# A change to a kernel

A Trainium2 kernel in Tile. Each change is traced through the code before it is run; then its result is given, and at the end why.

## The inputs

From the reference program:

~~~python
D_MODEL = 1024
BATCH = 1
SEQ = 1024
DEPTH = 1
D_MIX = D_MODEL
POOL_WIDTH = D_MIX // 4
POOL_WINDOWS = (2, 4, 8, 16)
N_POOL_GROUPS = len(POOL_WINDOWS)
POOL_GROUP_DIM = POOL_WIDTH // N_POOL_GROUPS
SSD_WIDTH = D_MIX - POOL_WIDTH
SSD_HEAD_DIM = 64
SSD_HEADS = SSD_WIDTH // SSD_HEAD_DIM
SSD_GROUPS = 4
SSD_HEADS_PER_GROUP = SSD_HEADS // SSD_GROUPS
SSD_STATE = 128
SSD_CONV = 4
SSD_CHUNK = 128
SSD_CONV_DIM = SSD_WIDTH + 2 * SSD_GROUPS * SSD_STATE
IN_PROJ_DIM = POOL_WIDTH + SSD_WIDTH + SSD_CONV_DIM + SSD_HEADS
N_EXPERT_GROUPS = 4
EXPERTS_PER_GROUP = 8
N_EXPERTS = N_EXPERT_GROUPS * EXPERTS_PER_GROUP
TOP_K = 2
EXPERT_FF = 512
MOE_BLOCK = 128
NORM_EPS = 1e-6
N_MIXERS = 4
HEAD_DIM = 64
N_Q_HEADS = D_MODEL // HEAD_DIM
N_KV_HEADS = 4
GQA_GROUP = N_Q_HEADS // N_KV_HEADS
ATTN_Q_DIM = N_Q_HEADS * HEAD_DIM
ATTN_KV_DIM = N_KV_HEADS * HEAD_DIM
ATTN_IN_DIM = ATTN_Q_DIM + 2 * ATTN_KV_DIM
SWA_WINDOW = 128
SWA_BLOCK = 128
MOBA_BLOCK = 256
def setup_inputs(seed=0):
    out = dict(first_inputs(seed))
    for name, value in second_inputs(seed + 1).items():
        if name != "x":
            out[name + "_2"] = value
    return out
def setup_inputs(seed=0):
    import zlib
    import numpy as np
    out = dict(_drawn_inputs(seed))
    spreads = {}
    factors = {'b_group': 6.06,
     'b_router': 4.984,
     'norm_mix_2': 5.799,
     'norm_ffn_2': 4.076,
     'swa_sinks_2': 31.464}
    for name, (base, spread) in spreads.items():
        noise = np.random.default_rng([zlib.crc32(name.encode()), seed]).standard_normal(out[name].shape)
        drawn = base * np.exp(spread * noise) if base else spread * noise
        out[name] = __import__('jax').numpy.asarray(drawn.astype(out[name].dtype))
    for name, factor in factors.items():
        out[name] = (out[name] * factor).astype(out[name].dtype)
    return out
~~~

## The kernel

This version passes the check below. Parts that the changes do not touch are left out, as marked.

~~~python
# ... lines 1 to 3 stand in the diff
import concourse.bass as bass
import concourse.tile as _tile
from concourse import mybir
from concourse.masks import make_identity
F32 = mybir.dt.float32
F32R = mybir.dt.float32r
BF16 = mybir.dt.bfloat16
I32 = mybir.dt.int32
U32 = mybir.dt.uint32
AF = mybir.ActivationFunctionType
ALU = mybir.AluOpType
AX = mybir.AxisListType
T = 1024
D = 1024
NT = 8
KC = 8
P = 128
EPS = 1e-6
def _view(ap, offset, dims):
    return bass.AP(tensor=ap.tensor, offset=ap.offset + offset, ap=dims)
class _Halves:
    def __init__(self, k, slots):
        self.k, self.slots, self.tiles = k, slots, {}
    def __call__(self, k, h):
        i = 4 * h + k // 2
        if i not in self.tiles:
            self.tiles[i] = self.k.S(self.slots[i], [P, 2, 512], F32R)
        return self.tiles[i][:, k % 2]
    def of(self, k, t):
        return self(k, t // 4)[:, (t % 4) * P:(t % 4 + 1) * P]
class _K:
    def __init__(self, es, nc, tc, I, out, dump=None, stop=99):
        self.nc, self.tc, self.I, self.out = nc, tc, I, out
# ... lines 37 to 40 left out
        self.slab = ent(tc.tile_pool(name="slab", bufs=1))
        self.small = ent(tc.tile_pool(name="small", bufs=2))
        self.psum = ent(tc.tile_pool(name="psum", bufs=1, space=bass.MemoryType.PSUM))
        self.acc_i = 0
    def S(self, i, shape=(P, 1024), dt=F32):
        return self.slab.tile(list(shape), dt, name=f"s{i}")
    def C(self, name, shape, dt=F32):
        return self.const.tile(list(shape), dt, name=name)
    def W(self, name, shape, dt=F32, bufs=None):
        if name == "hraw":
            bufs = 3
        return self.small.tile(list(shape), dt, name=name, bufs=bufs)
    def W1(self, name, shape, dt=F32):
        return self.small.tile(list(shape), dt, name=name, bufs=1)
    def bank(self, tag, shape=(P, 512), dt=F32):
        return self.psum.tile(list(shape), dt, name=tag)
    def acc(self, shape=(P, 512)):
        t = self.bank(f"a{self.acc_i % 3}", shape)
        self.acc_i += 1
        return t
    def constants(self):
        nc, I = self.nc, self.I
        cr = self.S(31, [8, P])
        nc.sync.dma_start(cr, I["c"].rearrange("a (b p) -> (a b) p", p=P))
        self.ident = self.C("ident", [P, P])
        make_identity(nc, self.ident)
        pc = self.bank("t0")
        nc.tensor.transpose(pc[:, :8], cr, self.ident[:8, :8])
        self.cs = self.C("cs", [P, 8])
        nc.scalar.activation(self.cs, pc[:, :8], AF.Silu)
        self.ones = self.C("ones", [P, P])
        nc.vector.memset(self.ones, 1.0)
        self.mhalf = self.C("mhalf", [P, 1])
# ... lines 74 to 76 left out
        self.tri = self.C("tri", [P, P])
        nc.vector.tensor_scalar(self.tri, jp, 0.0, None, op0=ALU.is_ge)
        st = self.S(11, [P, P])
        st2 = self.S(12, [P, P])
        rows = lambda name, n: I[name].flatten_outer_dims().rearrange("a (b p) -> (a b) p", p=P) \
            if len(I[name].shape) > 1 else I[name].rearrange("(b p) -> b p", p=P)
# ... lines 83 to 85 left out
        for name, n in (("b_ada", 48), ("conv_w", 56), ("conv_b", 14)):
            q.append((st[r:r + n], rows(name, n)))
# ... lines 88 to 91 left out
        for name, n in (("ssd_norm_w", 6), ("pool_scale", 2), ("final_norm_w", 8),
                        ("norm_mix_2", 8), ("norm_ffn_2", 8)):
            q.append((st2[r:r + n], rows(name, n)))
# ... lines 95 to 97 left out
        self.vec_rows = (st, n1, st2, n2)
        self.dtb = self.C("dtb", [P, 12])
        self.sel = self.C("sel", [P, 12])
        nc.vector.tensor_reduce(self.sel, self.ident.rearrange("p (g c) -> p c g", g=4)[:, 0:12], axis=AX.X, op=ALU.add)
        self.wdt = self.S(22, [P, KC, 32])
        nc.gpsimd.memset(self.wdt, 0.0)
        self.sums, self.rr = self.C("sums", [P, 8, 2]), self.C("rr", [P, 8])
        self.alog = self.C("alog", [P, 12])
        self.dsk = self.C("dsk", [P, 6])
        self.br = self.C("br", [P, 36])
        self.sink = self.C("sink", [P, 16])
        q.append((self.wdt[:, :, 0:12], I["w_in"].rearrange("a (k p) n -> (a p) k n", p=P)[:, :, 2816:2828]))
        q.append((self.dtb, _view(I["dt_bias"], 0, [[0, P], [1, 12]])))
        q.append((self.alog, _view(I["a_log"], 0, [[0, P], [1, 12]])))
        for h in range(2):
            q.append((self.dsk[64 * h:64 * h + 64], _view(I["d_skip"], h, [[0, 64], [2, 6]])))
        q.append((self.br[:, 0:4], _view(I["b_group"], 0, [[0, P], [1, 4]])))
        q.append((self.br[:, 4:36], _view(I["b_router"], 0, [[0, P], [1, 32]])))
        q.append((self.sink, _view(I["swa_sinks_2"], 0, [[0, P], [1, 16]])))
        self.little = q
    def vec_cols(self):
        nc = self.nc
        st, n1, st2, n2 = self.vec_rows
        pv = self.bank("t1")
        nc.tensor.transpose(pv[:, :n1], st[:n1], self.ident[:n1, :n1])
        nc.tensor.transpose(pv[:, 128:128 + n2], st2[:n2], self.ident[:n2, :n2])
        self.vc = self.C("vc", [P, 160])
        nc.vector.tensor_copy(self.vc[:, :n1], pv[:, :n1])
        nc.vector.tensor_copy(self.vc[:, 128:128 + n2], pv[:, 128:128 + n2])
        one = self.vcol("b_ada", 8, 8)
        nc.vector.tensor_scalar(one, one, 1.0, None, op0=ALU.add)
    def vcol(self, name, j, n=1):
        b, r = self.vecs[name]
        o = 128 * b + r + j
        return self.vc[:, o:o + n]
    def ada_first(self):
        nc, I = self.nc, self.I
        self.modc = self.C("modc", [P, 48])
        self.w_ada = I["w_ada"].rearrange("a (k p) n -> (a p) k n", p=P)
        acc = [self.S(42), self.S(41)]
        pm = self.bank("t0")
        ring = (31, 32, 33, 34, 35, 36, 37, 38, 39, 40)
        for part in range(2):
            for k in range(8):
                raw = self.S(ring[(8 * part + k) % 10])
                nc.sync.dma_start(raw, self.w_ada[:, k, part * 1024:(part + 1) * 1024])
                if k < 7 and self.little:
                    nc.sync.dma_start(*self.little.pop(0))
                c = self.cs[:, k:k + 1]
                if k == 0:
                    nc.vector.tensor_scalar(acc[part], raw, c, None, op0=ALU.mult)
                else:
                    nc.vector.scalar_tensor_tensor(acc[part], raw, c, acc[part], op0=ALU.mult, op1=ALU.add)
        self.vec_cols()
        for part in range(2):
            o = 8 * part
            for j in range(8):
                nc.tensor.matmul(pm[:, o + j:o + j + 1], acc[part][:, j * P:(j + 1) * P], self.ones[:, 0:1],
                                 start=True, stop=True)
            nc.vector.tensor_add(self.modc[:, o:o + 8], pm[:, o:o + 8], self.vcol("b_ada", o, 8))
    def ada_finish(self, acc, part):
        nc = self.nc
        n = len(acc)
# ... lines 161 to 189 left out
    def rstd(self, ss, out, n):
        self.nc.vector.tensor_scalar(out, ss, 1.0 / n, EPS, op0=ALU.mult, op1=ALU.add)
        self.nc.gpsimd.tensor_tensor(out, out, self.mhalf[:out.shape[0]].to_broadcast(list(out.shape)), op=ALU.pow)
    def h_transposed(self, xn, t0, scale, hi, lo, ks=range(KC)):
        nc = self.nc
        for k in ks:
            pt = self.acc()
            for i in range(4):
                nc.tensor.transpose(pt[:, i * P:(i + 1) * P], xn[i][:, k * P:(k + 1) * P], self.ident)
            a, b = hi(k, t0 // 4), lo(k, t0 // 4)
            nc.scalar.activation(a, pt, AF.Copy, scale=scale[:, k:k + 1])
            nc.vector.scalar_tensor_tensor(b, pt, scale[:, k:k + 1], a, op0=ALU.mult, op1=ALU.subtract)
# ... lines 202 to 204 left out
        raw = self.S(ring[0][i % len(ring[0])], [P, KC, m])
        self.nc.sync.dma_start(raw, w[:, :, col:col + m])
        return raw, m, ring[1][i % len(ring[1])], ring[2][i % len(ring[2])]
    def w_split(self, loaded):
        raw, m, h, l = loaded
        hi, lo = self.S(h, [P, KC, m], F32R), self.S(l, [P, KC, m], F32R)
# ... lines 211 to 213 left out
    def w_tile(self, w, col, m, ring):
        return self.w_split(self.w_load(w, col, m, ring))
# ... lines 216 to 218 left out
        ps = self.acc()
# ... lines 220 to 224 left out
    def proj_T(self, wt, m, hi, lo, evac):
        nc = self.nc
        wh, wl = wt
        ps = [self.acc(), self.acc()]
        for k in range(KC):
            for n, (a, b) in enumerate(((wh, hi), (wh, lo), (wl, hi))):
                for h in range(2):
                    nc.tensor.matmul(ps[h][:m], a[:, k, :], b(k, h),
                                     start=(k == 0 and n == 0), stop=(k == KC - 1 and n == 2))
        for h in range(2):
            evac(h, ps[h])
    def phase1(self):
        nc, I = self.nc, self.I
        self.wi = 0
        ring = ([16, 17], [18, 19], [20, 21])
        self.constants()
        self.ada_first()
        hi, lo = _Halves(self, (4, 5, 6, 7, 0, 1, 2, 3)), _Halves(self, (8, 9, 10, 11, 12, 13, 14, 15))
# ... lines 243 to 248 left out
        def weights(name):
            while name not in ready or order:
                done = name in ready
# ... lines 252 to 256 left out
        xt, xT, rs = [], [self.S(23 + k) for k in range(8)], {}
        dtT = self.S(36)
        E = mybir.EngineType
# ... lines 260 to 272 left out
        def norm(t):
            nc.scalar.activation(xt[t], xt[t], AF.Copy, scale=rs[t])
# ... lines 275 to 280 left out
        def put(h, k):
            raw, g = xT[k][:, h * 512:h * 512 + 512], 32 * (k % 4)
            nc.scalar.activation(raw, banks[h, k], AF.Identity, scale=sc1[:, k:k + 1], bias=sh1[:, k:k + 1])
            if k % 2 == 0 and h == 0:
                self.hold_act = nc.scalar.activation(hi(k, h), raw, AF.Copy)
            else:
                nc.vector.tensor_copy(hi(k, h), raw)
            self.hold = nc.vector.tensor_sub(lo(k, h), raw, hi(k, h))
            if k == 0:
                banks[h] = self.bank("t0")
            nc.tensor.matmul(banks[h][g:g + 32], self.wdt[:, k], raw, start=(k < 4), stop=(k >= 4))
            if k == 7:
                self.hold_act = nc.scalar.activation(dtT[:, h * 512:h * 512 + 512], banks[h], AF.Copy)
# ... lines 294 to 300 left out
        with self.tc.manual_schedule(engines={E.DVE, E.Activation, E.Pool}):
# ... lines 302 to 338 left out
        u2 = self.S(35, [P, 96])
# ... lines 340 to 360 left out
        pa = self.bank("t1")
# ... lines 362 to 383 left out
        self.ci = 0
# ... lines 385 to 387 left out
        def xbc(j):
            wt = ready.pop(j) if j < 2 else weights(j)
# ... lines 390 to 399 left out
            ci = cin[self.ci % 2]
# ... lines 401 to 403 left out
            def evac(h, ps):
                nc.scalar.activation(ci[:, 4 + h * 512:4 + (h + 1) * 512], ps, AF.Copy)
# ... lines 406 to 423 left out
        x4 = self.W1("x4", [P, 1024])
        def ssd(p, c):
            cs = slice(c * P, (c + 1) * P)
            hs = slice(6 * p, 6 * p + 6)
            pt = self.bank("t0")
# ... lines 429 to 494 left out
        def u_tile(j):
            wt = weights(f"u{j}")
# ... lines 497 to 502 left out
        def pool_windows(j):
            eng = nc.gpsimd
            src = uT[j]
            bufs = [self.S(33), self.S(34)]
            last = 2 * j + 1
            for lv in range(last + 1):
# ... lines 509 to 513 left out
                src = dst
# ... lines 515 to 523 left out
        def pool_map(j, h):
            ps = self.acc()
            sl = slice(h * 512, h * 512 + 512)
# ... lines 527 to 531 left out
        def gate(p, h):
            sl = slice(h * 512, h * 512 + 512)
# ... lines 534 to 536 left out
        def group_norm(p, h):
            sl = slice(h * 512, h * 512 + 512)
# ... lines 539 to 549 left out
            for jj in (0, 2, 1):
                j = 3 * p + jj
                ps = self.acc()
                for i in range(4):
                    src = rb[:, i, :] if jj == 1 else r2[:, i, jj // 2:jj // 2 + 1].to_broadcast([P, P])
# ... lines 555 to 557 left out
        def split_y(js, h):
            sl = slice(h * 512, h * 512 + 512)
# ... lines 560 to 594 left out
        ring = ([16, 17], [18, 19, 43], [20, 21, 44])
        self.wi = 0
# ... lines 597 to 643 left out
    def w_rows(self, src, half, k, raw_slot, hi_slot, lo_slot):
        nc = self.nc
        raw = self.S(raw_slot)
        nc.sync.dma_start(raw, src)
        hi = self.S(hi_slot, dt=F32R)
        lo = self.S(lo_slot, dt=F32R)
# ... lines 650 to 652 left out
    def out_weights(self, half, slots, raws):
        nc = self.nc
        w_out = self.I["w_out"].rearrange("a (k p) n -> (a p) k n", p=P)
        W = []
# ... lines 657 to 676 left out
    def phase2(self):
        nc, I = self.nc, self.I
        V = nc.vector
        def tile_half(t, half, W, g):
            sl = slice(half * 512, half * 512 + 512)
# ... lines 682 to 688 left out
        self.x1 = []
# ... lines 690 to 705 left out
        E = mybir.EngineType
# ... lines 707 to 714 left out
        with self.tc.manual_schedule(engines={E.DVE, E.Activation, E.Pool}):
# ... lines 716 to 744 left out
    def router_start(self):
        nc, I, tc = self.nc, self.I, self.tc
        V = nc.vector
        self.h2d = tc.dram_tile([T, D], F32, name="h2d")
# ... lines 749 to 763 left out
        self.A = A
# ... lines 765 to 776 left out
        E_ = 32
# ... lines 778 to 788 left out
        G = nc.gpsimd
        G.tensor_scalar(capt, i32, -3.0, 112.0, op0=ALU.mult, op1=ALU.add)
        G.tensor_scalar(capt, capt, 32.0, None, op0=ALU.max)
        for last, add in self.STEPS:
# ... lines 793 to 797 left out
        G.tensor_scalar(t_, baset, float(self.N3), None, op0=ALU.min)
        G.tensor_scalar(baset, baset, float(self.N2), None, op0=ALU.min)
        G.tensor_add(baset, baset, t_)
        G.tensor_add(baset, baset, i32)
        G.tensor_scalar(baset, baset, 128.0, None, op0=ALU.mult)
# ... lines 803 to 818 left out
        self.oh = A("oh", [P, 2, 8, 32])
# ... lines 820 to 824 left out
        V = nc.vector
# ... lines 826 to 873 left out
    def route(self, t0, t1):
        nc = self.nc
        V = nc.vector
        A = self.A
# ... lines 878 to 880 left out
        ts_ = slice(t0, t1)
        gl, el = self.lg[:, ts_, 0:4], self.lg[:, ts_, 4:36]
        oh, sb = self.oh, self.sb
# ... lines 884 to 917 left out
    def dispatch(self):
        nc = self.nc
        V = nc.vector
        A = self.A
# ... lines 922 to 924 left out
        oh = self.oh
        E_ = 32
# ... lines 927 to 929 left out
        junk = A("junk", [E_, 32])
# ... lines 931 to 937 left out
        key = A("key", [E_, 32])
        keyc, cntc, pos, cap, base, over, nov, shift = (col1(n) for n in (
            "keyc", "cntc", "pos", "cap", "base", "over", "nov", "shift"))
        V.scalar_tensor_tensor(key, cnt, 32.0, rio, op0=ALU.mult, op1=ALU.add)
# ... lines 942 to 959 left out
        V.scalar_tensor_tensor(shift, nov, 128.0, cap, op0=ALU.mult, op1=ALU.add)
# ... lines 961 to 966 left out
        at, ov = A("at", [P, 8, 32]), A("ov", [P, 8, 32])
        V.tensor_tensor(ov, rk, caprow, op=ALU.is_ge)
        V.tensor_tensor(at, rk, baserow, op=ALU.add)
# ... lines 970 to 977 left out
        V.tensor_tensor(ov, ov, shiftrow, op=ALU.mult)
        V.tensor_tensor(at, at, ov, op=ALU.add)
# ... lines 980 to 986 left out
        V.tensor_scalar(ri, ri, 127, None, op0=ALU.bitwise_and)
# ... lines 988 to 1003 left out
        pt = self.bank("a0")
# ... lines 1005 to 1015 left out
        V.tensor_scalar(tp, tf, float(T), ioc, op0=ALU.is_ge, op1=ALU.mult)
# ... lines 1017 to 1026 left out
        for i, (G, n) in enumerate(((2, self.N64), (4, self.N32))):
# ... lines 1028 to 1041 left out
        for i, (G, n) in enumerate(((2, self.N64), (4, self.N32))):
# ... lines 1043 to 1046 left out
    def gates(self):
        nc = self.nc
        V = nc.vector
        A = self.A
# ... lines 1051 to 1057 left out
        V.tensor_tensor(gs, gl, bc(gmx, 4), op=ALU.subtract)
        nc.scalar.activation(gs, gs, AF.Exp)
        pg = A("pg", [P, 8])
        V.tensor_reduce(pg, gs, axis=AX.X, op=ALU.add)
# ... lines 1062 to 1085 left out
        V.tensor_copy(self.gtp, parts_of(self.gt, self.bank("t0"))[:, 0:16])
# ... lines 1087 to 1094 left out
        for last, add in self.STEPS:
# ... lines 1096 to 1100 left out
    def phase4(self):
        nc, I = self.nc, self.I
        V = nc.vector
# ... lines 1104 to 1116 left out
        PAIRS = (("a0", "a1"), ("a2", "t0"), ("t1", "t2"))
# ... lines 1118 to 1125 left out
        def raw_weights(src, i=None):
# ... lines 1127 to 1130 left out
            load = nc.sync.dma_start(raw, src)
            if self.rawi == self.AHEAD + 1 and self.hold:
                self.tc.add_manual_dep(load.ins, self.hold.ins.name,
# ... lines 1134 to 1136 left out
        def weights(src):
# ... lines 1138 to 1141 left out
            lo = self.S(27 + i, dt=F32R)
# ... lines 1143 to 1173 left out
        def up(bs, wsrc, n=None):
            xs = [rows(b, min(P, n - P * i) if n else P) for i, b in enumerate(bs)]
            ps = [pair() for b in bs]
            for k in range(KC):
                wh, wl = weights(wsrc(k))
                s = slice((k % 4) * P, (k % 4 + 1) * P)
                for (xh, xl), pp in zip(xs, ps):
                    for n, (a, w) in enumerate(((xh, wh), (xh, wl), (xl, wh))):
                        for h in range(2):
                            nc.tensor.matmul(pp[h], a[:, k // 4, s], w[:, h * 512:(h + 1) * 512],
                                             start=(k == 0 and n == 0), stop=(k == 7 and n == 2))
            out = []
            for pp in ps:
                act = self.W("hraw", [P, 512])
                nc.scalar.activation(act, pp[0], AF.Silu)
                V.tensor_mul(act, act, pp[1])
                out.append(act)
            return out
        def down(bs, acts, wsrc, cap=None, last=False):
            at = []
            for act in acts:
                pt = rbank()
                for k in range(4):
                    nc.tensor.transpose(pt[:, k * P:(k + 1) * P], act[:, k * P:(k + 1) * P], self.ident)
                aT = self.S(self.aring[self.ai % len(self.aring)], [P, 2, 512], F32R)
                self.ai += 1
                nc.scalar.activation(aT[:, 0], pt, AF.Copy)
                V.tensor_sub(aT[:, 1], pt, aT[:, 0])
                at.append(aT)
            ps = [pair() for b in bs]
            for k in range(4):
                wh, wl = weights(wsrc(k))
                s = slice(k * P, (k + 1) * P)
                for aT, pp in zip(at, ps):
                    for n, (a, w) in enumerate(((0, wh), (0, wl), (1, wh))):
                        for h in range(2):
                            nc.tensor.matmul(pp[h], aT[:, a, s], w[:, h * 512:(h + 1) * 512],
                                             start=(k == 0 and n == 0), stop=(k == 3 and n == 2))
            for i, (b, pp) in enumerate(zip(bs, ps)):
                m = min(P, cap - P * i) if cap else P
                y = self.S(self.yring[self.yi % len(self.yring)])
                self.yi += 1
                for h in range(2):
                    sl = slice(h * 512, (h + 1) * 512)
                    if last:
                        V.scalar_tensor_tensor(y[:, sl], pp[h], self.gt[:, b:b + 1], self.g2b[:, sl],
                                               op0=ALU.mult, op1=ALU.mult)
                    else:
                        nc.scalar.activation(y[:, sl], pp[h], AF.Copy, scale=self.gt[:, b:b + 1])
                if not last:
                    nc.gpsimd.tensor_mul(y, y, self.g2b)
                scatter(self.x2d[:, :], self.dsti[0:m, b:b + 1], y[0:m], T + P)
# ... lines 1226 to 1244 left out
        def down_small(b, act, G, wsrc):
            M, N = P // G, D // G
            nch = N // 256
            pt = rbank()
# ... lines 1249 to 1270 left out
        first = [sum(caps[:p]) for p in range(32)]
        order = [0, 16, 6, 17, 7, 18, 2, 26, 8, 19, 1, 27, 20, 9, 21, 13, 3, 22, 10, 23, 4, 24, 11, 14, 5, 25, 12, 28,
                 15, 29, 30, 31]
        prev = None
        for pi, p in enumerate(order):
            bs = [first[p] + i for i in range(caps[p])]
            n = self.rows_of(p)
            if p == 0:
                pre += [raw_weights(w13[0, k]) for k in range(8)] + [raw_weights(w2[0, k], 16 + k) for k in range(4)]
                s13, s2 = (lambda k: pre[k]), (lambda k: pre[8 + k])
            else:
                ep = nc.values_load(self.ints[0:1, p:p + 1], engines=ES, min_val=0, max_val=31)
                s13 = lambda k, ep=ep: w13[bass.ds(ep, 1), k].rearrange("a p n -> (a p) n")
                s2 = lambda k, ep=ep: w2[bass.ds(ep, 1), k].rearrange("a p n -> (a p) n")
# ... lines 1285 to 1287 left out
            else:
                G = 2 if p < 16 + self.N64 else 4
# ... lines 1290 to 1298 left out
            prev = step
# ... lines 1300 to 1302 left out
        self.wi = 0
# ... lines 1304 to 1316 left out
    def norm_rows(self, x, dst, w=None):
        nc = self.nc
        ss = self.W("ss", [P, 2])
        junk = self.W("hraw", [P, 512])
        for h in range(2):
            nc.scalar.activation(junk, x[:, h * 512:(h + 1) * 512], AF.Square, accum_out=ss[:, h:h + 1])
        r = self.W("rs", [P, 1])
        nc.vector.tensor_add(r, ss[:, 0:1], ss[:, 1:2])
        self.rstd(r, r, D)
        if w is None:
            nc.vector.tensor_scalar(dst, x, r, None, op0=ALU.mult)
        else:
            nc.vector.scalar_tensor_tensor(dst, x, r, w, op0=ALU.mult, op1=ALU.mult)
    def row_dma(self, name, slot):
        dst = self.S(slot)
        self.nc.sync.dma_start(dst, _view(self.I[name], 0, [[0, P], [1, D]]))
        return dst
    def phase5(self):
        nc, I = self.nc, self.I
        V, G = nc.vector, nc.gpsimd
        fw = self.fw
        w = self.qkv
        ring = ([16, 39], [34, 36, 41], [38, 31, 42])
# ... lines 1340 to 1345 left out
        self.x1 = x
        qw = self.qw + [self.w_tile(w, 2 * P, P, ring)]
        hi, lo = _Halves(self, (0, 1, 2, 3, 4, 5, 6, 7)), _Halves(self, (8, 9, 10, 11, 12, 13, 14, 15))
        z = [self.S(23 + t) for t in range(8)]
        rrow = self.W1("x4", [P, 1024])
        sums, rr = self.sums, self.rr
# ... lines 1352 to 1361 left out
        def square(t, src, i):
            junk = self.W("hraw", [P, 1024], BF16)
# ... lines 1364 to 1366 left out
        def root(h):
            ts_ = slice(4 * h, 4 * h + 4)
# ... lines 1369 to 1372 left out
        def root_row(h):
            pt = self.bank("t0")
# ... lines 1375 to 1378 left out
        def first_block_out(h):
            r1 = self.W("cr1", [P, 4])
# ... lines 1381 to 1386 left out
        E = mybir.EngineType
        with self.tc.manual_schedule(engines={E.DVE, E.Activation, E.Pool}):
# ... lines 1389 to 1414 left out
            self.proj_half(qw[2], P, hi, lo, 0, q_evac(2))
            b1 += [self.bank(n) for n in ("t1", "t2", "r0")]
# ... lines 1417 to 1424 left out
            for j in range(3):
                self.proj_half(qw[j], P, hi, lo, 1, q_evac(j))
            first_block_out(0)
            first_block_out(1)
        for j in range(3, 8):
            if j > 3:
                qT[j] = self.S(19 + j)
            self.proj_T(self.w_tile(w, j * P, P, ring), P, hi, lo, q_evac(j))
        kd = [self.S(i) for i in (27, 28, 29, 30)]
        for j in range(2):
            def evac(h, ps):
                sl = slice(h * 512, (h + 1) * 512)
                for e in range(2):
                    pr = slice(64 * e, 64 * e + 64)
                    V.scalar_tensor_tensor(kd[2 * j + e][pr, sl], ps[pr], 8.0, rrow[pr, sl], op0=ALU.mult,
                                           op1=ALU.mult)
            self.proj_T(self.w_tile(w, 1024 + j * P, P, ring), P, hi, lo, evac)
# ... lines 1442 to 1444 left out
        for t in range(8):
            nc.sync.dma_start(self.h2d[t * P:(t + 1) * P, :], x[t])
        sl44 = self.W("m", [P, 3, 256])
        nd, mk, m2 = (sl44[:, i, :] for i in range(3))
        nc.gpsimd.iota(nd, pattern=[[1, 256]], base=-128, channel_multiplier=-1, allow_small_or_imprecise_dtypes=True)
        V.tensor_scalar(mk, nd, 0.5, None, op0=ALU.is_lt)
# ... lines 1451 to 1458 left out
        for k in range(2):
# ... lines 1460 to 1463 left out
            nc.scalar.activation(wh, raw, AF.Copy)
            V.tensor_sub(wl, raw, wh)
            wv.append((wh, wl))
        vs = {}
        oh, ol, sc, ms = {}, {}, {}, {}
        first = [self.S(43, [P, 2, 4, P]), self.S(44, [P, 2, 4, P])]
        SB = (("a0", "a1"), ("r0", "r1"))
        def v_proj(t):
            if t % 4 == 0:
                vs[t // 4] = self.S((32, 41)[t // 4], [P, 4, 256])
            ps = self.bank("t1" if t in (1, 3) else "a2")
            for k in range(8):
                wh, wl = wv[k // 4]
                for n, (a, b) in enumerate(((hi, wh), (hi, wl), (lo, wh))):
                    nc.tensor.matmul(ps[:, 0:256], a.of(k, t), b[:, k % 4, :],
                                     start=(k == 0 and n == 0), stop=(k == 7 and n == 2))
            return lambda: nc.scalar.activation(vs[t // 4][:, t % 4, :], ps[:, 0:256], AF.Copy, scale=rr[:, t:t + 1])
        def scores(idx):
            b, kv = divmod(idx, 4)
            qs = slice(b * P, (b + 1) * P)
            k0 = 0 if b else 128
            nk = 256 - k0
            m = self.W("am", [P, 4])
            s_ = sc[idx] = self.S((43, 42, 16, 44)[idx % 4], [P, 4, 256]) if b else first[idx // 2][:, idx % 2]
            heads = []
            ps = [self.bank(n) for n in SB[idx % 2]]
            for i in range(4):
                e, g2 = i % 2, i // 2
                h = 4 * kv + i
                pr = slice(64 * e, 64 * e + 64)
                heads.append((i, h, ps[e][:, 256 * g2:256 * g2 + nk]))
                nc.tensor.matmul(heads[i][2], qT[h // 2][pr, qs], kd[kv][pr, b * P - 128 + k0:(b + 1) * P],
                                 start=True, stop=True)
            for i, h, ps in heads:
                V.tensor_tensor_reduce(out=s_[:, i, 0:nk], in0=ps, in1=bias[kv][:, i, k0:256], scale=1.0,
                                       scalar=sink[:, h:h + 1], op0=ALU.add, op1=ALU.max, accum_out=m[:, i:i + 1])
            nm = self.W("anm", [P, 4])
            V.tensor_scalar(nm, m, -1.0, None, op0=ALU.mult)
            es = self.W("aes", [P, 4])
            V.tensor_sub(es, sink[:, 4 * kv:4 * kv + 4], m)
            ms[idx] = nm, es, nk
        def share(idx):
            nm, es, nk = ms.pop(idx)
            s_ = sc[idx]
            den = self.W("aden", [P, 4])
            for i in range(4):
                nc.scalar.activation(s_[:, i, 0:nk], s_[:, i, 0:nk], AF.Exp, bias=nm[:, i:i + 1],
                                     accum_out=den[:, i:i + 1])
# ... lines 1512 to 1516 left out
        def turn(idx):
            out = []
            s_ = sc.pop(idx)
            for kt in range(2 if idx >= 4 else 1):
                pt = self.bank(f"t{kt}", [P, 4, P])
                for i in range(4):
                    nc.tensor.transpose(pt[:, (i % 2) * 2 + i // 2, :], s_[:, i, kt * P:(kt + 1) * P], self.ident)
                pT = self.W(("m", "hraw")[kt], [P, 4, P])
                if kt == 0:
                    nc.scalar.activation(pT, pt, AF.Copy)
                else:
                    V.tensor_copy(pT, pt)
                out.append(pT)
            return out
        def values(idx, pTs):
            b, kv = divmod(idx, 4)
            if kv == 0:
                oh[b], ol[b] = self.S(b, [P, 8, P], F32R), self.S(8 + b, [P, 8, P], F32R)
            po = self.bank((("a2", "t2") if b else ("t1", "t2"))[idx % 2], [P, 2, P])
            nkt = len(pTs)
            for kt, pT in enumerate(pTs):
# ... lines 1538 to 1542 left out
        LAG = 3
        fill = {0: (0,), 1: (1,), 2: (2, 3), 3: (4,), 4: (5,), 5: (6,), 6: (7,)}
        with self.tc.manual_schedule(engines={E.PE, E.DVE, E.Activation, E.Pool}):
            low = None
            for it in range(32 + LAG):
                done = it - LAG
                if done >= 0:
                    pT = turn(done)
                if it < 32:
                    scores(it)
                if 0 < it < 33:
                    share(it - 1)
                if low:
                    low()
                    low = None
                if done >= 0:
                    b, kv = divmod(done, 4)
                    po = values(done, pT)
                    oh_, ol_ = oh[b][:, 2 * kv:2 * kv + 2, :], ol[b][:, 2 * kv:2 * kv + 2, :]
                out = [v_proj(t) for t in fill.get(it, ())]
                if done >= 0:
                    nc.scalar.activation(oh_, po, AF.Copy)
                    low = lambda po=po, oh_=oh_, ol_=ol_: V.tensor_sub(ol_, po, oh_)
                for f in out:
                    f()
            low()
        w_out = I["swa_w_out_2"].rearrange("a (k p) n -> (a p) k n", p=P)
        W = [self.w_rows(w_out[:, k, :], 0, k, 39, *((34, 38), (36, 31), (17, 22), (33, 35), (37, 40), (23, 24),
                                                     (25, 26), (27, 28))[k]) for k in range(8)]
# ... lines 1572 to 1657 stand in the diff
        k.phase1()
        k.phase2()
        if dump and "x1" in dump:
            for t in range(8):
                nc.sync.dma_start(dump["x1"][t * P:(t + 1) * P], k.x1[t])
        if stop > 2:
            k.phase4()
        if stop > 4:
            k.phase5()
            k.phase6()
def kernel(**inputs):
    from concourse.bass_utils import run_bass_kernel_spmd as _run
    names = [n for n in _NAMES]
    nc = _bacc.Bacc("TRN2", target_bir_lowering=False, num_devices=1)
    arrays = {n: _np.ascontiguousarray(_np.asarray(inputs[n])) for n in names}
    I = {n: nc.dram_tensor(n, a.shape, mybir.dt.from_np(a.dtype), kind="ExternalInput").ap() for n, a in arrays.items()}
    out = nc.dram_tensor("out_0_dram", (1, T, D), F32, kind="ExternalOutput").ap()
    with _tile.TileContext(nc, schedule_with_timeline_sim=True) as tc:
        _build(nc, tc, I, out)
    if not nc.is_finalized():
        nc.finalize()
    r = _run(nc, [arrays], core_ids=[0])
    return r.results[0]["out_0_dram"]
_NAMES = ("x", "c", "w_ada", "b_ada", "w_in", "w_pool", "pool_scale", "conv_w", "conv_b", "dt_bias", "a_log",
          "d_skip", "ssd_norm_w", "w_out", "w_group", "b_group", "w_router", "b_router", "w13", "w2",
          "final_norm_w", "norm_mix_2", "norm_ffn_2", "swa_w_in_2", "swa_sinks_2", "swa_w_out_2",
          "ffn_w_gate_up_2", "ffn_w_down_2", "final_norm_2")
~~~

## The check

Each version is built for the chip and then run in the instruction-level simulator with its race detector on. The run must end, and the outputs must be finite and agree with the reference within bounds. A version can fail by a data race, a semaphore race, a deadlock, NaN or inf, wrong values, a read of memory that it has not written, or a refusal by the build. The simulator fills memory that was never written with NaN and refuses most reads of bytes that still belong to an earlier tile. Tile gives a tile its slot at its first write; tiles of one tag take their slots in the order in which the code first writes them, while other ready work may be reordered; a deadlock over slots is found when the kernel is built.

## Change 1, to the kernel above

~~~diff
--- before.py
+++ after.py
@@ -1,3 +1,4 @@
+from collections import deque
 from contextlib import ExitStack
 import numpy as _np
 import concourse.bacc as _bacc
@@ -1572,86 +1573,298 @@
         for t in range(8):
             x[t] = self.S((18, 19, 20, 21, 43, 44, 42, 16)[t])
             nc.sync.dma_start(x[t], self.h2d[t * P:(t + 1) * P, :])
-        for t in range(8):
-            ps = [self.acc(), self.acc()]
-            for k in range(8):
-                for n, (a, b) in enumerate(((oh, 0), (oh, 1), (ol, 0))):
-                    for h in range(2):
-                        nc.tensor.matmul(ps[h], a[t][:, k, :], W[k][b][:, h * 512:(h + 1) * 512],
-                                         start=(k == 0 and n == 0), stop=(k == 7 and n == 2))
-            for h in range(2):
-                sl = slice(h * 512, h * 512 + 512)
-                V.tensor_add(x[t][:, sl], x[t][:, sl], ps[h])
+        self.oh, self.ol, self.wo = oh, ol, W
+    FF = 22
+    PAIRS = {1: ("a11", "b11"), 2: ("a12", "b21"), 3: ("s4", "b22"), 4: ("a22", "t4"), 5: ("s1", "t1"),
+             6: ("s2", "t2"), 7: ("s3", "t3")}
     def phase6(self):
         nc, I = self.nc, self.I
-        V = nc.vector
-        x = self.x1
-        FF = 22
-        hi, lo = _Halves(self, (0, 1, 2, 3, 4, 5, 6, 7)), _Halves(self, (8, 9, 10, 11, 12, 13, 14, 15))
-        for half in range(2):
-            xn = []
-            for i in range(4):
-                t = half * 4 + i
-                n = self.S(23 + t)
-                self.norm_rows(x[t], n)
-                xn.append(n)
-            self.h_transposed(xn, half * 4, self.vcol("norm_ffn_2", 0, 8), hi, lo)
-        ring = ([17, 39], [40, 41], [22, 31])
+        V, G, A = nc.vector, nc.gpsimd, nc.scalar
+        FF, H = self.FF, 512
+        x, oh, ol, W = self.x1, self.oh, self.ol, self.wo
+        E = mybir.EngineType
         w = I["ffn_w_gate_up_2"].rearrange("a (k p) n -> (a p) k n", p=P)
         wd = I["ffn_w_down_2"].rearrange("a (k p) n -> (a p) k n", p=P)
-        fin = None
-        ah, al, wt = {}, {}, {}
-        def up(j):
-            g = self.S(38)
-            self.proj_T(self.w_tile(w, j * P, P, ring), P, hi, lo,
-                        lambda h, ps: nc.scalar.activation(g[:, h * 512:(h + 1) * 512], ps, AF.Silu))
-            ah[j] = self.S(23 + j % 4, dt=F32R)
-            al[j] = self.S(27 + j % 4, dt=F32R)
-            def evac(h, ps):
-                sl = slice(h * 512, (h + 1) * 512)
-                V.tensor_mul(g[:, sl], g[:, sl], ps)
-                nc.scalar.activation(ah[j][:, sl], g[:, sl], AF.Copy)
-                V.tensor_sub(al[j][:, sl], g[:, sl], ah[j][:, sl])
-            self.proj_T(self.w_tile(w, 2816 + j * P, P, ring), P, hi, lo, evac)
-        def wdown(j):
-            raw = self.S([17, 39][self.wi % 2])
-            self.wi += 1
-            nc.sync.dma_start(raw, wd[:, j, :])
-            h_ = self.S(32 + j % 3, dt=F32R)
-            l_ = self.S(35 + j % 3, dt=F32R)
-            nc.scalar.activation(h_, raw, AF.Copy)
-            V.tensor_sub(l_, raw, h_)
-            wt[j] = (h_, l_)
-        def down(js, last):
+        fd = self.tc.dram_tile([FF * P, T], F32, name="fd")
+        nf = self.vcol("norm_ffn_2", 0, 8)
+        nfn = self.C("nfn", [P, 8])
+        V.tensor_scalar(nfn, nf, -1.0, None, op0=ALU.mult)
+        free = deque((29, 30, 32, 41, 39))
+        bfree = deque(("a0", "a1", "a2", "t0", "t1", "t2", "r0", "r1"))
+        held = {}
+        def get(key, shape=(P, 1024), dt=F32):
+            held[key] = free.popleft()
+            return self.S(held[key], shape, dt)
+        def put(*keys):
+            for k in keys:
+                free.append(held.pop(k))
+        def bank():
+            tag = bfree.popleft()
+            return tag, self.bank(tag)
+        def half(r):
+            return slice(r * H, (r + 1) * H)
+        st = {j: {} for j in range(FF)}
+        seq = [(0, 1), (1, 1), (0, 2), (1, 2)] + [(j, p) for j in (0, 1) for p in (5, 6, 7, 4, 3)]
+        seq += [(j, p) for j in range(2, FF - 2) for p in (1, 4, 6, 7, 5, 2, 3)]
+        seq += [(j, p) for p in (1, 2, 4, 6, 7, 5, 3) for j in (FF - 2, FF - 1)]
+        first = {j: min(i for i, q in enumerate(seq) if q[0] == j) for j in range(FF)}
+        X = {}
+        LEAD = 5
+        def load(j):
+            for n, c in (("g", 0), ("u", FF)):
+                st[j][n] = get((n, j), (P, KC, P))
+                nc.sync.dma_start(st[j][n], w[:, :, (c + j) * P:(c + j + 1) * P])
+        def sums(j):
+            g, u = st[j]["g"], st[j]["u"]
+            s12, s34 = get(("s12", j), (P, 2, 4, P)), get(("s34", j), (P, 2, 4, P))
+            G.tensor_add(s12[:, 0], u[:, 0:4], u[:, 4:8])
+            G.tensor_sub(s12[:, 1], s12[:, 0], g[:, 0:4])
+            G.tensor_sub(s34[:, 0], g[:, 0:4], u[:, 0:4])
+            G.tensor_sub(s34[:, 1], g[:, 4:8], s12[:, 1])
+            st[j].update(a11=g[:, 0:4], a12=g[:, 4:8], a22=u[:, 4:8], s1=s12[:, 0], s2=s12[:, 1], s3=s34[:, 0],
+                         s4=s34[:, 1], done=set())
+        prepped = []
+        def prep(i):
+            prepped.append(i)
+            j, p = seq[i]
+            if "done" not in st[j]:
+                sums(j)
+            src = st[j][self.PAIRS[p][0]]
+            t = get(("w", i), (P, 2, 4, P), F32R)
+            A.activation(t[:, 0], src, AF.Copy)
+            V.tensor_sub(t[:, 1], src, t[:, 0])
+            st[j]["w", p] = t
+            d = st[j]["done"]
+            d.add(p)
+            for k, n in (("g", {1, 2}), ("u", {4}), ("s12", {5, 6}), ("s34", {7, 3})):
+                if n <= d and p in n:
+                    put((k, j))
+        def product(i):
+            j, p = seq[i]
+            tag, ps = st[j]["b", p] = bank()
+            t = st[j].pop(("w", p))
+            xs = X[self.PAIRS[p][1]]
+            for k in range(4):
+                for n, (a, b) in enumerate(((0, 0), (0, 1), (1, 0))):
+                    nc.tensor.matmul(ps, t[:, a, k], xs[k][:, b], start=(k == 0 and n == 0), stop=(k == 3 and n == 2))
+            put(("w", i))
+        def evac(i):
+            j, p = seq[i]
+            s = st[j]
+            have = s.setdefault("have", set())
+            have.add(p)
+            def ps(p, last=True):
+                if last:
+                    bfree.append(s["b", p][0])
+                return s["b", p][1]
+            def u1():
+                s["u1"] = self.W("m", [P, H])
+                A.activation(s["u1"], ps(1), AF.Copy)
+            def u2():
+                s["u2"] = self.W("hraw", [P, H])
+                V.tensor_add(s["u2"], s["u1"], ps(6))
+            def u3():
+                s["u3"] = self.W("hraw", [P, H])
+                V.tensor_add(s["u3"], s["u2"], ps(7))
+                s["act"] = get(("act", j))
+            def c21():
+                V.tensor_add(s["act"][:, 0:H], s["u3"], ps(4))
+            def c22():
+                V.tensor_add(s["act"][:, H:], s["u3"], ps(5, False))
+                V.tensor_add(s["u2"], s["u2"], ps(5))
+            def c11():
+                V.tensor_add(s["u1"], s["u1"], ps(2))
+                A.activation(s["u1"], s["u1"], AF.Silu)
+            def c12():
+                V.tensor_add(s["u2"], s["u2"], ps(3))
+                A.activation(s["u2"], s["u2"], AF.Silu)
+            def act0():
+                G.tensor_mul(s["act"][:, 0:H], s["act"][:, 0:H], s["u1"])
+            def act1():
+                G.tensor_mul(s["act"][:, H:], s["act"][:, H:], s["u2"])
+            def out():
+                nc.sync.dma_start(fd[j * P:(j + 1) * P, :], s["act"])
+                put(("act", j))
+            rules = s.setdefault("rules", [
+                ({1}, u1), ({1, 6}, u2), ({1, 6, 7}, u3), ({1, 4, 6, 7}, c21), ({1, 5, 6, 7}, c22), ({1, 2, 6}, c11),
+                ({1, 3, 5, 6, 7}, c12), ({1, 2, 4, 6, 7}, act0), ({1, 3, 5, 6, 7}, act1), (set(range(1, 8)), out)])
+            for r in [r for r in rules if r[0] <= have]:
+                rules.remove(r)
+                r[1]()
+        xn, f32 = {}, {}
+        def norm(t):
+            nc.sync.dma_start(self.h2d[t * P:(t + 1) * P, :], x[t])
+            ss = self.W("ss", [P, 2])
+            for h in range(2):
+                junk = self.W("hraw", [P, H])
+                A.activation(junk, x[t][:, half(h)], AF.Square, accum_out=ss[:, h:h + 1])
+            r = self.W("rs", [P, 1])
+            V.tensor_add(r, ss[:, 0:1], ss[:, 1:2])
+            self.rstd(r, r, D)
+            xn[t] = get(("xn", t))
+            V.tensor_scalar(xn[t], x[t], r, None, op0=ALU.mult)
+        def turned(h, k):
+            tag, pt = bank()
+            for i in range(4):
+                nc.tensor.transpose(pt[:, i * P:(i + 1) * P], xn[4 * h + i][:, k * P:(k + 1) * P], self.ident)
+            return tag, pt
+        def parts(name, k, src):
+            X.setdefault(name, {})[k] = t = get((name, k), (P, 2, H), F32R)
+            A.activation(t[:, 0], src, AF.Copy)
+            V.tensor_sub(t[:, 1], src, t[:, 0])
+        def temp(name, k):
+            if k % 2 == 0:
+                f32[name, k // 2] = get((name, "f", k // 2), (P, 2, H))
+            return f32[name, k // 2][:, k % 2]
+        def of(name, k):
+            return f32[name, k // 2][:, k % 2]
+        def dead(name):
+            put((name, "f", 0), (name, "f", 1))
+        def half0(k):
+            for name, c in (("b11", k), ("b21", k + 4)):
+                tag, pt = turned(0, c)
+                b = temp(name, k)
+                A.activation(b, pt, AF.Copy, scale=nf[:, c:c + 1])
+                bfree.append(tag)
+                parts(name, k, b)
+        def half1(k):
+            ta, pa = turned(1, k)
+            tb, pb = turned(1, k + 4)
+            b, t1, t3 = temp("b22", k), temp("t1", k), temp("t3", k)
+            V.scalar_tensor_tensor(t1, pa, nf[:, k:k + 1], of("b11", k), op0=ALU.mult, op1=ALU.subtract)
+            A.activation(b, pb, AF.Copy, scale=nf[:, k + 4:k + 5])
+            V.scalar_tensor_tensor(t3, pa, nfn[:, k:k + 1], b, op0=ALU.mult, op1=ALU.add)
+            bfree.extend((ta, tb))
+            t2 = temp("t2", k)
+            G.tensor_sub(t2, b, t1)
+            parts("t1", k, t1)
+        chunks = [[0, 1]] + [list(range(c, c + 4)) for c in range(2, FF, 4)]
+        todo = deque((n, j) for c in chunks for j in c for n in ("a", "d"))
+        ad = {}
+        def fetch():
+            n, j = todo.popleft()
+            raw = get("raw")
+            nc.sync.dma_start(raw, fd[j * P:(j + 1) * P, :] if n == "a" else wd[:, j, :])
+            hi, lo = get((n, "h", j), dt=F32R), get((n, "l", j), dt=F32R)
+            A.activation(hi, raw, AF.Copy)
+            V.tensor_sub(lo, raw, hi)
+            put("raw")
+            ad[n, j] = hi, lo
+        with self.tc.manual_schedule(engines={E.PE, E.DVE, E.Activation, E.Pool}):
             for t in range(8):
-                ts_ = slice(t * P, (t + 1) * P)
-                ps = [self.bank("t0"), self.bank("t1")] if t % 2 else [self.bank("t2"), self.acc()]
-                for ji, j in enumerate(js):
-                    for n, (a, b) in enumerate(((ah, 0), (ah, 1), (al, 0))):
+                ps = [bank(), bank()]
+                for k in range(8):
+                    for n, (a, b) in enumerate(((oh, 0), (oh, 1), (ol, 0))):
                         for h in range(2):
-                            nc.tensor.matmul(ps[h], a[j][:, ts_], wt[j][b][:, h * 512:(h + 1) * 512],
-                                             start=(ji == 0 and n == 0), stop=(j == js[-1] and n == 2))
+                            nc.tensor.matmul(ps[h][1], a[t][:, k, :], W[k][b][:, half(h)],
+                                             start=(k == 0 and n == 0), stop=(k == 7 and n == 2))
+                    if t in (4, 5) and k in (3, 7):
+                        half0(2 * (t - 4) + k // 4)
+                        if t == 5 and k == 7:
+                            for i in range(4):
+                                put(("xn", i))
+                    if t == 7:
+                        if k < 4:
+                            free.extend(((34, 38), (36, 31), (17, 22), (33, 35))[k])
+                        if k == 5:
+                            prep(0)
+                        if k == 7:
+                            prep(1)
+                free.extend((t, 8 + t))
                 for h in range(2):
-                    sl = slice(h * 512, h * 512 + 512)
-                    V.tensor_add(x[t][:, sl], x[t][:, sl], ps[h])
+                    V.tensor_add(x[t][:, half(h)], x[t][:, half(h)], ps[h][1])
+                    bfree.append(ps[h][0])
+                norm(t)
+                free.append((18, 19, 20, 21, 43, 44, 42, 16)[t])
+                if t == 5:
+                    load(0)
+                if t == 6:
+                    load(1)
+            free.extend((37, 40, 23, 24, 25, 26, 27, 28))
+            prep(2)
+            product(0)
+            half1(0)
+            half1(1)
+            evac(0)
+            prep(3)
+            product(1)
+            half1(2)
+            half1(3)
+            evac(1)
+            for i in range(4, 8):
+                put(("xn", i))
+            dead("b11")
+            prep(4)
+            product(2)
+            evac(2)
+            prep(5)
+            for k in range(4):
+                parts("t2", k, of("t2", k))
+            dead("t1")
+            product(3)
+            evac(3)
+            prep(6)
+            for k in range(4):
+                parts("t3", k, of("t3", k))
+                G.tensor_sub(of("t3", k), of("b21", k), of("t2", k))
+            product(4)
+            prep(7)
+            for k in range(4):
+                parts("t4", k, of("t3", k))
+            product(5)
+            evac(4)
+            prep(8)
+            for k in range(4):
+                parts("b22", k, of("b22", k))
+            for name in ("b21", "b22", "t2", "t3"):
+                dead(name)
+            for i in range(6, len(seq)):
+                j = seq[min(i + LEAD + 7, len(seq) - 1)][0]
+                if "g" not in st[j]:
+                    load(j)
+                while i + LEAD >= len(prepped) and len(prepped) < len(seq):
+                    prep(len(prepped))
+                product(i)
+                evac(i - 1)
+                p = seq[i][1]
+                if i + 1 == len(seq) or seq[i][0] == FF - 1:
+                    put(*((self.PAIRS[p][1], k) for k in range(4)))
+                if i + LEAD >= len(seq) and len(todo) > len(chunks) * 0 and len(free) >= 3 and len(ad) < 4:
+                    fetch()
+            evac(len(seq) - 1)
+            for t in range(8):
+                x[t] = get(("x", t))
+                nc.sync.dma_start(x[t], self.h2d[t * P:(t + 1) * P, :])
+            fin = None
+            prev = None
+            for ci, js in enumerate(chunks):
+                last = ci == len(chunks) - 1
                 if last:
-                    o = self.S([0, 1][t % 2])
-                    self.norm_rows(x[t], o, fin)
-                    nc.sync.dma_start(self.out[0, t * P:(t + 1) * P, :], o)
-        chunks = [[0, 1, 2], [3, 4, 5], [6, 7, 8], [9, 10, 11], [12, 13, 14], [15, 16, 17], [18, 19, 20], [21]]
-        for ci, js in enumerate(chunks):
-            for j in js:
-                if j > 0 and ci > 0 and j == js[0]:
-                    continue
-                up(j)
-                wdown(j)
-            if js[-1] + 1 < FF:
-                up(js[-1] + 1)
-            else:
-                fin = self.row_dma("final_norm_2", 2)
-            down(js, js[-1] + 1 == FF)
-            if js[-1] + 1 < FF:
-                wdown(js[-1] + 1)
+                    get("fin")
+                    fin = self.row_dma("final_norm_2", held["fin"])
+                for t in range(8):
+                    while len(ad) < 2 * sum(len(c) for c in chunks[:ci + 1]):
+                        fetch()
+                    if todo and len(free) >= 3 and t < 8:
+                        fetch()
+                    ts_ = slice(t * P, (t + 1) * P)
+                    ps = [bank(), bank()]
+                    for ji, j in enumerate(js):
+                        for n, (a, b) in enumerate(((0, 0), (0, 1), (1, 0))):
+                            for h in range(2):
+                                nc.tensor.matmul(ps[h][1], ad["a", j][a][:, ts_], ad["d", j][b][:, half(h)],
+                                                 start=(ji == 0 and n == 0), stop=(j == js[-1] and n == 2))
+                    for h in range(2):
+                        V.tensor_add(x[t][:, half(h)], x[t][:, half(h)], ps[h][1])
+                        bfree.append(ps[h][0])
+                    if last:
+                        get("o")
+                        o = self.S(held["o"])
+                        self.norm_rows(x[t], o, fin)
+                        nc.sync.dma_start(self.out[0, t * P:(t + 1) * P, :], o)
+                        put("o")
+                for j in js:
+                    put(("a", "h", j), ("a", "l", j), ("d", "h", j), ("d", "l", j))
 def _build(nc, tc, I, out, dump=None, stop=99):
     with ExitStack() as es:
         k = _K(es, nc, tc, I, out, dump, stop)
~~~

### Trace

1. The diff, hunk by hunk.
- Imports `deque`.
- The output projection moves from `phase5` into `phase6`, through `self.oh, self.ol, self.wo`.
- `PAIRS` names seven Strassen-Winograd products. `fd` is a new DRAM tile [2816, 1024], and `nfn` is a new const tile.
- `free`/`get`/`put` hand out slab tags, and `bfree` hands out eight PSUM tags.
- `load`, `sums`, `prep`, `product` and `evac` replace `up`. `norm`, `half0`, `half1` and `parts` replace `h_transposed`.
- `fetch` replaces `wdown`. The down loop uses chunks [0,1], then groups of four. All of it sits in `manual_schedule` with PE, DVE, ACT and Pool.

2. Algebra. A11=g[0:4], A12=g[4:8], A21=u[0:4], A22=u[4:8]. B11 and B21 are tokens of half 0; B12=`pa` and B22=`pb` are half 1.
- S1=A21+A22, S2=S1-A11, S3=A11-A21, S4=A12-S2, as in `sums`.
- `t1`=B12-B11, `t2`=B22-T1, `t3`=B22-B12. `G.tensor_sub(of("t3"), of("b21"), of("t2"))` gives t4=B21-T2, the negated form.
- u2=P1+P6, u3=u2+P7.
- C21=u3+P4=A21B11+A22B21, because u3=A21B11+A22·T2 and P4=A22(B21-T2).
- C22=u3+P5, C11=P1+P2, C12=u2+P5+P3.
- Silu lands on C11 and C12, the gate, and multiplies C21 and C22. The columns are `(c+j)*P` with c=22, which is 2816+j·128 as before.
The algebra is exact.

3. Rule order, j=2 to 19, sequence 1,4,6,7,5,2,3.
- After 7, `u3` then `c21` fire in list order. After 5, `c22` fires; after 2, `c11` and `act0`; after 3, `c12`, `act1`, `out`.
- `u2` reads `u1` before `c11` overwrites it, since `c11` needs 6. `u3` reads `u2` before `c22` updates it, since `c22` needs 7.
- For j=0 the order is 1,2,5,6,7,4,3. At 6: `u2`, `c11`. At 7: `u3`, `c22`. At 4: `c21`, `act0`. At 3: the rest.

4. Small-pool tags. "m" has 2 buffers and "hraw" has 3.
- `u1` of j=0 and j=1 are both live at evac(1), which fills both "m" slots. `u1[2]` (seq 14) comes after `act0` of j=0 (seq 7).
- For "hraw": u2[0], u3[0], u2[1], then u3[1] needs the slot of u2[0], released by `act1` at evac(8), before evac(11).
- The tail interleaves j=20 and 21: (20,1),(21,1),(20,2),(21,2),(20,4),(21,4),(20,6),(21,6),(20,7),(21,7),(20,5)...
- `u1[20]` and `u1[21]` take both "m" slots once j=19 is done.
- At (20,6), u2[20] takes an "hraw" slot. At (21,6), u2[21] takes one. At (20,7), u3[20] takes the third.
- At (21,7), `u3` calls `self.W("hraw", [P, H])` for a fourth tile, written by `V.tensor_add(s["u3"], s["u2"], ps(7))`.

5. Is any of the three "hraw" tiles dead by then?
- u2[20] is still read and written by `c22` at (20,5), `c12` at (20,3) and `act1`.
- u2[21] is read by this very instruction.
- u3[20] has been read by `c21`, but `c22` still has to run `V.tensor_add(s["act"][:, H:], s["u3"], ps(5, False))`, which needs product (20,5), evaluated one step later.
`W` sets `bufs = 3` for "hraw", so four tiles are live on three slots.

6. Could reordering free a slot?
- `c22[20]` depends on u3[20] and on bank P5 of j=20, not on u3[21]. If DVE could run it ahead, u3[20] would be released and u3[21] would get the slot.
- Code order: loop trip i=(20,5) issues `product(20,5)`, then `evac(21,7)`, which emits `u3[21]`. Trip (21,5) emits `c22[20]` afterwards.
- The block is under `manual_schedule(engines={E.PE, E.DVE, E.Activation, E.Pool})`. The Trainium skill does not say what this call does.
- The existing use in `phase5`, with hand-placed `LAG` interleaving and a deferred `low()`, reads as pinning each named engine to code order.
- The Trainium skill, "PSUM — Partial Sum Buffer", states that the VectorE queue is strict FIFO. With code order pinned, `u3[21]` waits at the head of DVE for a slot, and `c22[20]`, which releases it, sits behind it on the same queue.
- The other candidate, u2[20], needs `c22[20]` and `c12[20]`, also later on DVE.
That is a cycle over slots.

7. Recheck of the tail sequence. `[(j, p) for p in (1, 2, 4, 6, 7, 5, 3) for j in (FF - 2, FF - 1)]` has p outermost, so 7 runs for both j before 5. The rule `({1, 6, 7}, u3)` fires at (21,7) because 1 and 6 are present. The "hraw" tiles of j=19 are dead by then and add nothing. The count of four stands.

8. PSUM tags in the tail. P1 is freed by `u1`. P2[20], P2[21], P4[20], P4[21] are held, then P6[20] and P6[21] make 6. Evaluating (20,6) frees P6 and P2 of j=20, so the peak stays within 8. In the front, t=4 holds 2 banks plus 1 in `half0`. `half1` holds product 0's bank plus 2.

9. Slab deque, front. The count starts at 5.
- Each t adds 2, `norm` takes 1, and the x slot adds 1: 13 after t=3.
- t=4: `half0(0)` takes 4 and `half0(1)` takes 2, leaving 7; 9 after the tile.
- t=5: 6 more are taken, leaving 3; four `xn` return, 7; then 9; `load(0)` leaves 7.
- t=6: 9, then 7 after `load(1)`.
- t=7: +8 gives 15; `prep(0)` and `prep(1)` take 3 each, 9; then 11, and +8 gives 19.
- `prep(2)` takes 1 and returns g[0]. The four `half1` calls take 8 temps and 4 parts, against the returns from products, so the count stays near 8.
- At t=7, `free.extend` releases W[k] after its last matmul in code. The deque does not empty here.

10. Operands.
- Pool reads only SBUF in `sums`, `act0`, `act1` and `t2`.
- Each DVE instruction takes at most one PSUM input. In `half1`, `pa` is read by DVE alone and `pb` by ACT alone.
- `h2d` is rewritten in `norm` after the load of the same rows, chained through `x[t]`. `fd` rows are written by `out` before `fetch`, which starts with j=0.
- The down phase holds 8 x tiles plus up to 32 split tiles out of 45 slots, and optional fetches are guarded by `len(free) >= 3`.

11. Weighing. The algebra, banks, operands and front slot counts close on printed lines. The tail needs four live "hraw" tiles on three slots. The instruction that releases one follows the blocked write on DVE inside the manual schedule. If DVE order were free, the version could pass. With the order pinned, the cycle is certain and is found at build, before any run. The forecast is a deadlock over "hraw" slots at `u3` for j=21.

Verdict before the run: it deadlocks (chance of passing: 14 in 100).

### Result

The version deadlocked.

~~~text
DeadlockException: Deadlock detected!
Tile s29_20220 (needed by I-20221, InstDMACopy from kernel.py::1747) is waiting for a slot of tag 's29' (without tag= or offset=, a tile's tag is its name) of pool 'slab' (bufs=1); all of that tag's slots are held by s29_20023.
Tile s12_20310 (needed by I-20311, InstDMACopy from kernel.py::1747) is waiting for a slot of tag 's12' (without tag= or offset=, a tile's tag is its name) of pool 'slab' (bufs=1); all of that tag's slots are held by s12_20088.
Tile s44_20412 (needed by I-20413, InstDMACopy from kernel.py::1747) is waiting for a slot of tag 's44' (without tag= or offset=, a tile's tag is its name) of pool 'slab' (bufs=1); all of that tag's slots are held by s44_19983.
Tile hraw_19976 (needed by I-19977, InstTensorTensor from kernel.py::1668) is waiting for a slot of tag 'hraw' (without tag= or offset=, a tile's tag is its name) of pool 'small' (bufs=3); all of that tag's slots are held by hraw_19915, hraw_19935, hraw_19952.
Tile s5_20344 (needed by I-20345, InstDMACopy from kernel.py::1747) is waiting for a slot of tag 's5' (without tag= or offset=, a tile's tag is its name) of pool 'slab' (bufs=1); all of that tag's slots are held by s5_20154.
Tile s36_20480 (needed by I-20481, InstDMACopy from kernel.py::1747) is waiting for a slot of tag 's36' (without tag= or offset=, a tile's tag is its name) of pool 'slab' (bufs=1); all of that tag's slots are held by s36_20242.
If the tiles on a line above must be live at the same time, raise bufs= for their tag or give some of them another tag.
  line 1888, in kernel: with _tile.TileContext(nc, schedule_with_timeline_sim=True) as tc:
~~~

## Trying a fix

Steps 4 to 6 found it: `hraw_19976`, written by I-19977, is `u3` of j=21, and its three holders fit the live tiles listed there. The "slab" lines are `fetch` loads queued behind. The repair must drop one live tile; `u3` fits in the `act` half overwritten last.

~~~diff
--- before.py
+++ after.py
@@ -1665,7 +1665,7 @@
                 V.tensor_add(s["u2"], s["u1"], ps(6))
             def u3():
-                s["u3"] = self.W("hraw", [P, H])
+                s["act"] = get(("act", j))
+                s["u3"] = s["act"][:, H:] if 4 in have else s["act"][:, 0:H]
                 V.tensor_add(s["u3"], s["u2"], ps(7))
-                s["act"] = get(("act", j))
             def c21():
                 V.tensor_add(s["act"][:, 0:H], s["u3"], ps(4))
~~~

Only `u2` of two values of j now needs "hraw", two tiles on three slots. With P4 present, `c21` reads the upper half before `c22` adds to it in place; for j=0 and 1, `c22` reads the lower half before `c21` does so. The slab deque keeps its order and counts. The risk is a fault hidden so far: slot order in the fetch phase, a race, or the numeric bound. A pass is more likely than not. Chance of passing: 76 in 100.

The patched version passed the check.

The run confirms that the deadlock is gone and that both placements of `u3` pass the check; the patched version was not run on a chip. The patch cures the fault for the check. "The repair must drop one live tile" is too strong: a fourth "hraw" slot, where space allows, or another tail order would also serve. The sum now needs a slab slot before its add, and nothing of the change is undone.

## Why change 1 failed

The rule comes from the message's own advice: tiles of one tag that are live together need as many slots, unless the instruction that frees one can still run first. Here `c22` of j=20, the first to free one, is emitted after the blocked add on the same engine inside `manual_schedule`. Before the change the up product was finished in slab tile `g = self.S(38)`, and "hraw" in `phase6` served only the short-lived `junk` of `norm_rows`.

On a chip. The build stops while the instructions are being ordered, so no program exists and nothing reaches a chip.

The trace in hindsight. Steps 4 to 6 decided it. Step 6 rested on a guess about `manual_schedule`; the deadlock settles that DVE did not run `c22` of j=20 ahead of the blocked add.

Step 4 is loose where `u3[1]` "needs the slot of u2[0]": `c21` reads u3[0] for the last time at evac(7), so that slot comes free earlier and serves as well. Its conclusion for j=0 and 1 holds.

Step 9 is loose at "the count stays near 8". From 19, `prep(2)` and `product(0)` give 20, `half1(0)` and `half1(1)` take 6, `prep(3)` and `product(1)` give 15, and `half1(2)` and `half1(3)` take 6, leaving 9. The count then rises to 15, `parts("t4")` later brings it to 6 and `parts("b22")` to 3. Its conclusion holds: the patched version keeps this handout unchanged and passes. The pass likewise supports the algebra of step 2 in the simulator.

To carry over. When a change interleaves two iterations of a loop inside `manual_schedule`, count the live tiles of each pool tag at the interleaved point against its `bufs`, and check whether the instruction that releases a slot must itself wait for the blocked write, through the order of its engine, as here, or through data.
